# A change to a kernel

A Trainium2 kernel in raw Bass. Each change is traced through the code before it is run; then its result is given, and at the end why.

## The inputs

From the reference program:

~~~python
D_MODEL = 1024
BATCH = 1
SEQ = 1024
DEPTH = 1
GRID_W = 64
CTX_LEN = 256
D_MIX = D_MODEL
D_MLSTM = D_MIX // 2
D_CONV = D_MIX - D_MLSTM
M_HEADS = 4
V_DIM = D_MLSTM // M_HEADS
QK_DIM = V_DIM // 2
D_QK = M_HEADS * QK_DIM
N_GATES = 4 * M_HEADS
CHUNK = 128
CONV_WIDTH = 31
N_EXPERTS = 64
TOP_K = 8
D_EXPERT = D_MODEL // 4
D_SHARED = D_EXPERT
ROUTE_SCALE = 2.5
EXPERT_BLOCK = 128
EPS = 1e-6
IN_SPLITS = (D_QK, 2 * D_QK, 2 * D_QK + D_MLSTM, 2 * D_QK + 2 * D_MLSTM,
             2 * D_QK + 2 * D_MLSTM + N_GATES, 2 * D_QK + 2 * D_MLSTM + N_GATES + D_CONV)
D_IN = 2 * D_QK + 2 * D_MLSTM + N_GATES + 2 * D_CONV
CHUNK_2 = 64
LEFT_CHUNKS = 8
BAND = LEFT_CHUNKS + 1
ATTN_HEADS = 8
HEAD_DIM = 64
D_ATTN = ATTN_HEADS * HEAD_DIM
MAX_REL = 256
REL_FUTURE = CHUNK_2 - 1
N_REL = REL_FUTURE + MAX_REL + 1
D_SSM = D_MODEL // 2
SSM_GROUP = 16
SSM_GROUPS = D_SSM // SSM_GROUP
SSM_STATE = 64
STEP_MIN = 0.001
STEP_MAX = 0.1
N_BRANCH = 2
N_GROUPS = 4
TOP_K_2 = 2
def setup_inputs(seed=0):
    out = dict(first_inputs(seed))
    for name, value in second_inputs(seed + 1).items():
        if name != "x":
            out[name + "_2"] = value
    return out
def setup_inputs(seed=0):
    import zlib
    import numpy as np
    out = dict(_drawn_inputs(seed))
    spreads = {}
    factors = {'conv_ln_b': 2.819,
     'mix_norm_gain_2': 3.657,
     'b_gate_2': 8.0,
     'q_gain_2': 8.0,
     'k_gain_2': 5.985,
     'rel_bias_2': 5.44,
     'ssm_lambda_re_2': 64.0,
     'ssm_log_step_2': 18.887,
     'ssm_b_re_2': 31.728,
     'ssm_b_im_2': 24.624,
     'ssm_c_re_2': 28.848,
     'ssm_c_im_2': 24.952,
     'b_glu_2': 23.275,
     'group_bias_2': 46.705,
     'expert_bias_2': 33.413,
     'ssm_lambda_im_2': 6.289,
     'ffn_norm_gain_2': 4.721}
    for name, (base, spread) in spreads.items():
        noise = np.random.default_rng([zlib.crc32(name.encode()), seed]).standard_normal(out[name].shape)
        drawn = base * np.exp(spread * noise) if base else spread * noise
        out[name] = jnp.asarray(drawn.astype(out[name].dtype))
    for name, factor in factors.items():
        out[name] = (out[name] * factor).astype(out[name].dtype)
    return out
~~~

## The kernel

This version passes the check below. Parts that the changes do not touch are left out, as marked.

~~~python
import math
from contextlib import ExitStack
import concourse.bass as bass
from concourse import mybir
F32 = mybir.dt.float32
F32R = mybir.dt.float32r
I32 = mybir.dt.int32
ACT = mybir.ActivationFunctionType
ALU = mybir.AluOpType
AX_X = mybir.AxisListType.X
P = 128
D = 1024
KD = D // P
# ... lines 14 to 37 left out
        self.sem, self.n = nc.alloc_semaphore(name), 0
# ... lines 39 to 43 left out
    def link(self, eng, ins):
        self.then(ins)
        self.wait(eng)
# ... lines 47 to 50 left out
    s.nc, s.A, s.out = nc, A, out
    sb = lambda name, shape, dt=F32: nc.alloc_sbuf_tensor(name, shape, dt)
    s.psum = nc.alloc_psum_tensor("psum", [P, 8 * 512], F32)
    s.bank = [s.psum[:, i * 512:(i + 1) * 512] for i in range(8)]
    s.ident = sb("ident", [P, P])
# ... lines 56 to 72 left out
    s.act_c = Chain(nc, "act_own")
# ... lines 74 to 80 left out
def sem(s, name):
    s.sems.append(s.nc.alloc_semaphore(name))
    return s.sems[-1]
# ... lines 84 to 87 left out
def here(s):
    return -(-s.nc.sbuf_base // 32) * 32
# ... lines 90 to 95 left out
        sb = lambda n: s.mixer.enter_context(s.nc.sbuf_tensor(n, [P, self.ALL], F32))
        self.ss, self.rs = sb("norm_ss"), sb("norm_rs")
        self.landed = [sem(s, f"norm_landed{i}") for i in range(self.ALL)]
# ... lines 99 to 121 left out
    def inverse(self, dve, part):
        c, half = self.s.dve_c, self.part(part).stop // 2
        dve.wait_ge(self.summed_a, half)
        dve.wait_ge(self.summed_v, half)
        ss = self.columns(self.ss, part)
        c.link(dve, dve.tensor_scalar(ss, ss, 1.0 / D, EPS, ALU.mult, ALU.add))
        dve.reciprocal(ss, ss).then_inc(self.inverted, 1)
    def root(self, act, part):
        act.wait_ge(self.inverted, part + 1)
        act.activation(self.columns(self.rs, part), self.columns(self.ss, part), ACT.Sqrt).then_inc(self.rooted, 1)
# ... lines 132 to 136 left out
        act.activation(self.tile(i), self.tile(i), ACT.Copy, scale=self.rs[:, i:i + 1]).then_inc(self.scaled_a, 1)
# ... lines 138 to 142 left out
        to = s.hcT[:, k, :] if g == 0 else s.hT[:, k, (g - 1) * n:g * n]
# ... lines 144 to 183 left out
    nc, A = s.nc, s.A
# ... lines 185 to 303 left out
        self.s, self.at, self.slots, self.products, self.part, self.gain_row = s, at, slots, products, part, gain_row
        self.product_ready, self.added = sem(s, "ada_product_ready"), sem(s, "ada_added")
        self.ada_in = [sem(s, f"ada_in{i}") for i in range(2)]
        self.rows_in, self.gain_in = sem(s, "ada_rows_in"), [sem(s, f"ada_gain_in{i}") for i in range(2)]
        self.ada_used, self.finished = sem(s, "ada_used"), sem(s, "ada_finished")
    def load(self, pool):
        A, s = self.s.A, self.s
        src = A["w_ada"][0].rearrange("(h k p) n -> h p k n", p=P, h=2)
        for h in range(2):
            c0 = (2 + 3 * h) * D
            pool.dma_start(s.gpost[:, h, :], A["b_ada"][0:1, c0:c0 + D].to_broadcast([P, D])).then_inc(self.rows_in, 16)
        n_gain = 0
        for q in range(2 * self.TILES):
            j, kh = divmod(q, 2)
            if q >= 2:
                self.add(pool, q - 2)
                pool.wait_ge(self.ada_used, q - 1)
            c0 = 2 * D + j * 512
            pool.dma_start(self.slots[q % 2], src[kh][:, :, c0:c0 + 512]).then_inc(self.ada_in[q % 2], 16)
            if kh == 0 and (2 + j // 2) % 3 == 2:
                if n_gain >= 2:
                    pool.wait_ge(self.finished, n_gain - 1)
                name = ("g_post_mix", "g_post_ffn")[n_gain // 2]
                pool.dma_start(self.gain_row[:, j % 2, :], A[name][0:1, (j % 2) * 512:(j % 2) * 512 + 512].to_broadcast([P, 512])).then_inc(self.gain_in[j % 2], 16)
                n_gain += 1
        for q in range(2 * self.TILES - 2, 2 * self.TILES):
            self.add(pool, q)
# ... lines 331 to 342 left out
    def add(self, pool, q):
        j, kh = divmod(q, 2)
        to = self.part[:, j % 2, :]
        if kh == 0 and j >= 2:
            pool.wait_ge(self.tile_done, self.at[j - 2] + 1)
        for k in range(self.KH):
            n = self.KH * q + k
            pool.wait_ge(self.product_ready, n + 1)
            if kh == 0 and k == 0:
                pool.tensor_copy(to, self.products[:, n % 2, :]).then_inc(self.added, 1)
            else:
                pool.wait_ge(self.added, n)
                pool.tensor_tensor(to, to, self.products[:, n % 2, :], ALU.add).then_inc(self.added, 1)
# ... lines 356 to 365 left out
        section, half = 2 + j // 2, j % 2
# ... lines 367 to 392 left out
def stage_project(s):
    nc, A = s.nc, s.A
    plan = project_plan()
    by_act = ("kt", "gb")
    place = []
# ... lines 398 to 400 left out
        place.append(count[kind in by_act])
    first = {kind: min(i for i, p in enumerate(plan) if p[0] == kind) for kind in ("qk", "v", "kt", "gt", "o", "ga", "gb")}
    last_of = {kind: max(i for i, p in enumerate(plan) if p[0] == kind) for kind in ("qk", "v", "kt", "gt", "o", "ga", "gb")}
    gated = [i for i, entry in enumerate(plan) if entry[0] == "ga"]
    with nc.sbuf_tensor("b_gt", [P, 2, N_GT], F32) as b_gt:
        weights, ring, w_ready = s.mixer_weights, s.mixer_weights.ring, s.mixer_weights.ready
# ... lines 407 to 413 left out
        with nc.Block() as block, nc.sbuf_tensor("w_gt", [P, KD, N_GT], F32) as w_gt, \
                nc.sbuf_tensor("ada_part", [P, 2, 512], F32) as part, \
                nc.sbuf_tensor("ada_gain", [P, 2, 512], F32) as gain_row:
# ... lines 417 to 591 left out
        for to, g0 in ((V["LI"], 0), (V["FG"], H1)):
# ... lines 593 to 605 left out
        c.link(act, act.activation(AB, AB, ACT.Exp, scale=-1.0))
        act.activation(AB, AB, ACT.Ln, bias=1.0).then_inc(self.logs_ready, 1)
# ... lines 608 to 666 left out
        self.ring = s.nc.alloc_sbuf_tensor_at("w_ring", [P, 2, KD, 512], F32, offset=self.AT)
        self.w_in = s.A["w_in"][0].rearrange("(k p) n -> p k n", p=P)
        self.ready = {k: sem(s, f"w_{k}_in") for k in ("qk", "v", "gt", "o", "gab0", "gab1")}
    def load(self, sp, slot, c0, name, to=0, n=512):
        for k in range(0, KD, 4):
            sp.dma_start(self.ring[:, slot, k:k + 4, to:to + n], self.w_in[:, k:k + 4, c0:c0 + n]).then_inc(self.ready[name], 16)
# ... lines 673 to 686 left out
    sb = lambda name, shape: s.mixer.enter_context(nc.sbuf_tensor(name, shape, F32))
# ... lines 688 to 702 left out
    pairs = [(j, d, k) for j in range(STEPS) for d in range(2) for k in range(H1 // 2)]
# ... lines 704 to 713 left out
    halves = [(n, m) for n in range(2) for m in range(KC)]
# ... lines 715 to 717 left out
        sb = lambda n, shape: stack.enter_context(nc.sbuf_tensor(n, shape, F32))
# ... lines 719 to 722 left out
        NM_high, NM_low = (sb(f"NM_{n}", [NCOL, P]) for n in ("high", "low"))
        NM4 = [sb(f"NM4_{n}", [NCOL, H1, P]) for n in ("high", "low")]
# ... lines 725 to 943 left out
def stage_mix(s):
# ... lines 945 to 947 left out
    half = lambda u, k: s.bank[4 + 2 * (u % 2) + k // 2][:, (k % 2) * 2 * P:(k % 2 + 1) * 2 * P]
    to_hT = lambda u, k: s.hT[:, k, u * 2 * P:(u + 1) * 2 * P]
    gain = lambda k: s.vec[:, VEC["norm_g"] + k:VEC["norm_g"] + k + 1]
    with nc.Block() as block:
# ... lines 952 to 983 left out
        def _(act):
            act.wait_ge(h_inv, 1)
            act.activation(s.hs[:, :], s.hs[:, :], ACT.Sqrt).then_inc(h_root, 1)
            for u in range(NU):
                for i in (2 * u, 2 * u + 1):
                    n, m = divmod(i, KC)
                    g, b = VEC["conv_ln_g"] + m, VEC["conv_ln_b"] + m
                    s.act_c.then(act.activation(s.hT[:, KD // 2 + m, n * N:(n + 1) * N], s.y[:, m, n * N:(n + 1) * N], ACT.Silu,
                                                scale=s.vec[:, g:g + 1], bias=s.vec[:, b:b + 1]))
# ... lines 993 to 995 left out
class OutNorm:
    LAG = 2
    def __init__(self, s, name, stack, src_T, src_low, w_src, x_src, gain, shift, rows_to, keep, router, src_high=None, post=None, bias_src=None, y=None):
# ... lines 999 to 1002 left out
        sb = lambda n, shape, dt=F32: stack.enter_context(nc.sbuf_tensor(f"{name}_{n}", shape, dt))
        with nc.sbuf_tensor(f"{name}_w_low", [P, KD, D], F32) as self.w_low:
            pass
        self.w, self.w_high = sb("w", [P, KD, D]), sb("w_high", [P, KD, D])
# ... lines 1007 to 1010 left out
        self.gain_row = sb("gain", [P, D])
# ... lines 1012 to 1015 left out
        new = lambda x: sem(s, f"{name}_{x}")
        self.w_in = [new(f"w_in{i}") for i in range(KD // 2)]
        self.b_in, self.x_in, self.w_cut, self.w_ready, self.src_cut = (new(x) for x in ("b_in", "x_in", "w_cut", "w_ready", "src_cut"))
        self.src_ready = new("src_ready")
        self.spread, self.gain_set, self.shift_set = (new(x) for x in ("spread", "gain_set", "shift_set"))
        self.done, self.moved, self.y_summed, self.y_inverted, self.y_rooted, self.y_scaled = (
            new(x) for x in ("done", "moved", "y_summed", "y_inverted", "y_rooted", "y_scaled"))
        self.added = [new(f"added_{x}") for x in ("v", "p")]
        self.x_summed, self.x_inverted, self.x_rooted, self.scaled = (new(x) for x in ("x_summed", "x_inverted", "x_rooted", "scaled"))
# ... lines 1025 to 1035 left out
    split = staticmethod(lambda x: x.rearrange("p (q k) -> p k q", k=KD))
# ... lines 1037 to 1072 left out
    def products(self, pe, i, ks):
        R = self.R
        t, n = divmod(i, 2)
        to = self.s.bank[i % 4]
        rows, cols = slice(t * P, (t + 1) * P), slice(n * 512, (n + 1) * 512)
# ... lines 1078 to 1082 left out
    def turn(self, pe, t):
        s = self.s
        if self.router.raw:
            self.wait_x(pe, t)
            rows = s.x[:, t, :]
        else:
            self.wait_normed(pe, t)
            rows = self.y[:, t % self.SLOTS, :]
# ... lines 1091 to 1105 left out
    def tensor(self, pe):
# ... lines 1107 to 1119 left out
        def half(i):
# ... lines 1121 to 1154 left out
    def scalar(self, act):
# ... lines 1156 to 1177 left out
        def root(sums, inverted, rooted, t):
            act.wait_ge(inverted, t + 1)
            act.activation(sums[:, t:t + 1], sums[:, t:t + 1], ACT.Sqrt).then_inc(rooted, 1)
        def sum_x(t):
            self.wait_x(act, t)
            if self.post is not None:
                act.wait_ge(self.y_summed, t + 1)
            elif t >= 1:
                act.wait_ge(self.x_summed, t)
            act.activation(self.sq[:, :], s.x[:, t, :], ACT.Square, accum_out=self.sums[:, t:t + 1]).then_inc(self.x_summed, 1)
# ... lines 1188 to 1234 left out
    def add(self, eng, t):
        if t < 2:
            eng.wait_ge(self.x_in, 16 * NT)
        eng.wait_ge(self.y_scaled, t + 1)
        x = self.s.x[:, t, :]
        eng.tensor_tensor(x, x, self.y[:, t % self.SLOTS, :], ALU.add).then_inc(self.added[t % 2], 1)
# ... lines 1241 to 1246 left out
    def take(self, dve, t):
        s = self.s
        for i in (2 * t, 2 * t + 1):
            dve.wait_ge(self.done, i + 1)
            if i % 2 == 0 and t >= self.SLOTS and self.post is not None:
                dve.wait_ge(self.turned, 2 * (t - self.SLOTS + 1))
                dve.wait_ge(self.stored[t % self.SLOTS], 16 * (t // self.SLOTS))
            cols = slice((i % 2) * 512, (i % 2) * 512 + 512)
            other = self.b[:, cols] if self.post is not None else s.x[:, t, cols]
            to = self.y[:, t % self.SLOTS, cols] if self.post is not None else s.x[:, t, cols]
            dve.tensor_tensor(to, s.bank[i % 4], other, ALU.add).then_inc(self.moved, 1)
    def inverse(self, dve, sums, summed, inverted, t):
        one = sums[:, t:t + 1]
        dve.wait_ge(summed, t + 1)
        self.s.dve_c.link(dve, dve.tensor_scalar(one, one, 1.0 / D, EPS, ALU.mult, ALU.add))
        dve.reciprocal(one, one).then_inc(inverted, 1)
# ... lines 1263 to 1340 left out
class Moe:
    def __init__(self, s, name, E, K, F, direct, acc=None, second=None):
# ... lines 1343 to 1345 left out
        self.rows = nc.dram_tensor(f"{name}_rows", (T, D), F32, kind="Internal").ap()
        self.acc = nc.dram_tensor(f"{name}_acc", (T, D), F32, kind="Internal").ap() if acc is None else acc
        self.accs = [self.acc] if second is None else [self.acc, second]
# ... lines 1349 to 1353 left out
        self.follow, self.first_rows = None, None
# ... lines 1355 to 1358 left out
        self.raw_at = -(-s.nc.sbuf_base // 32) * 32
        self.raw = []
# ... lines 1361 to 1364 left out
        self.low = nc.alloc_sbuf_tensor_at(f"{name}_low", [P, self.RAW * 6144], F32, offset=self.raw_at)
        self.high = nc.alloc_sbuf_tensor_at(f"{name}_high", [P, self.HIGH * 4096], F32, offset=s.x_at)
        self.high_down = nc.alloc_sbuf_tensor_at(f"{name}_high_down", [P, self.RAW * 2048], F32, offset=s.x_at + self.HIGH * 4096 * 4)
        self.w_high, self.w_low = sem(s, f"{name}_w_high"), sem(s, f"{name}_w_low")
# ... lines 1369 to 1374 left out
    LANDING_AT = 221120
# ... lines 1376 to 1381 left out
    def cut_high(self, act, e, r, ep):
        act.wait_ge(self.gu_in[r], 32 * (ep + 1))
        for part in (self.GATE, self.UP):
            at = (r % 2) * 4096 + part.start
            act.activation(self.high[:, at:at + 2048].bitcast(F32R), self.raw[r][:, part], ACT.Copy).then_inc(self.w_high, 1)
        act.wait_ge(self.dn_in[r], 16 * (ep + 1))
        act.activation(self.high_down[:, r * 2048:(r + 1) * 2048].bitcast(F32R), self.raw[r][:, self.DOWN], ACT.Copy).then_inc(self.w_high, 1)
    def cut_low(self, dve, e, r, i):
        part = (self.GATE, self.UP, self.DOWN)[i]
        at = r * 6144 + part.start
        hi = self.high_down[:, r * 2048:(r + 1) * 2048] if i == 2 else self.high[:, (r % 2) * 4096 + part.start:(r % 2) * 4096 + part.stop]
        dve.wait_ge(self.w_high, 3 * e + i + 1)
        dve.tensor_tensor(self.low[:, at:at + 2048].bitcast(F32R), self.raw[r][:, part], hi, ALU.subtract).then_inc(self.w_low, 1)
    def add_slot(self, s, r):
        self.raw.append(self.buffers.enter_context(s.nc.sbuf_tensor(f"{self.name}_raw{r}", [P, 6144], F32)))
    def load_gate_up(self, sp, e, r):
        for part, src in zip((self.GATE, self.UP), self.sources):
            sp.dma_start(self.raw[r][:, part], src[bass.ds(e, 1), :, :].rearrange("o (p k) f -> p (o k f)", p=P)).then_inc(self.gu_in[r], 16)
    def load_down(self, sp, e, r):
        sp.dma_start(self.raw[r][:, self.DOWN].rearrange("p (k d) -> p k d", d=D),
                     self.sources[2][bass.ds(e, 1), :, :].rearrange("o (k p) d -> p (o k) d", p=P)).then_inc(self.dn_in[r], 16)
    def load(self, sp, e, r):
        self.load_gate_up(sp, e, r)
# ... lines 1405 to 1416 stand in the diff
    def load_x(self, sp):
        for t in range(self.TILES):
            sp.dma_start(self.s.x[:, t, :], self.x_src[t * P:(t + 1) * P, :]).then_inc(self.x_landed, 16)
    def wait(self, sp):
        for h in range(2):
            sp.wait_ge(self.landed[h], 16)
        sp.wait_ge(self.x_landed, 16 * self.TILES)
class Router1:
    HALF = NT // 2
    raw = False
# ... lines 1427 to 1429 left out
        self.s, self.mo, E = s, mo, mo.E
# ... lines 1431 to 1434 left out
    def hold(self, stack):
        E = self.mo.E
        sb = lambda n, shape: stack.enter_context(self.s.nc.sbuf_tensor(n, shape, F32))
# ... lines 1438 to 1441 left out
    def load(self, sp):
        A = self.s.A
        sp.dma_start(self.w[:, :, :], A["w_router"][0].rearrange("(p k) e -> p k e", p=P)).then_inc(self.w_in, 16)
        sp.dma_start(self.b[:, :], A["b_router"][0:1, :].to_broadcast([P, self.mo.E])).then_inc(self.w_in, 16)
# ... lines 1446 to 1503 left out
def stage_dispatch(s, mo, gate, mask, start, idx, row_w, side=None):
# ... lines 1505 to 1511 left out
    with ExitStack() as stack:
        sb = lambda n, shape, dt=F32: stack.enter_context(nc.sbuf_tensor(f"{name}_{n}", shape, dt))
        key, blocks, before = sb("key", [P, NT, E]), sb("blocks", [P, E]), sb("before", [P, NT + 1, E])
# ... lines 1515 to 1517 left out
        place, of_block = sb("place", [P, R]), sb("of_block", [P, R])
        weight, weight_high, weight_low = sb("weight", [P, R]), sb("weight_high", [P, R]), sb("weight_low", [P, R])
        found, value = sb("found", [P, R, E]), sb("value", [P, R, 3, NB])
        here, in_block = sb("here", [P, R, P]), sb("in_block", [P, R, NB])
# ... lines 1522 to 1564 left out
                def add(q):
                    pe.wait_ge(direct_ready, q + 1)
                    for j in range(R):
                        last = pe.matmul(lists, F(here[:, j, :]), F(value[:, j, :, :].rearrange("p c b -> p (c b)")),
                                         start=(q == 0 and j == 0), stop=(q == CHUNKS - 1 and j == R - 1 and not TL))
                    last.then_inc(direct_used, 1)
# ... lines 1571 to 1697 left out
def stage_experts(s, mo, start, idx, row_w):
# ... lines 1699 to 1702 left out
    with ExitStack() as stack:
        sb = lambda n, shape, dt=F32: stack.enter_context(nc.sbuf_tensor(f"{name}_{n}", shape, dt))
        for r in range(2, mo.RAW):
# ... lines 1706 to 1716 stand in the diff
        gu_done, silu_ready, hid_ready, hid_turned = (sem(s, f"{name}_{x}") for x in ("gu_done", "silu_ready", "hid_ready", "hid_turned"))
        hh_ready, hl_ready, down_done, y_ready = (sem(s, f"{name}_{x}") for x in ("hh_ready", "hl_ready", "down_done", "y_ready"))
# ... lines 1719 to 1728 left out
        def experts(eng, one):
            with eng.Fori(0, E // 4 - 1) as ep:
                end = None
                for b in range(4):
                    end = one(4 * ep + b, b, ep, False, end)
            end = None
            for b in range(4):
                end = one(E - 4 + b, b, E // 4 - 1, b == 3, end)
        with nc.Block() as block:
            @block.sync
            def _(sp):
# ... lines 1740 to 1746 left out
                        sp.wait_ge(down_done, after + 1 + HEAD)
                        mo.load_down(sp, 4 * ep + b, b)
# ... lines 1749 to 1759 stand in the diff
                    pool.wait_ge(gathered[q], 16 * n)
                    pool.sem_inc(rows_in, 1)
                def free_y(q, n):
                    pool.wait_ge(added[q], 16 * n)
                    pool.sem_inc(y_free, 1)
                def scatter(c, q, ready, n):
                    pool.tensor_copy(is_now[q][:, :], idx[:, bass.ds(c, 1)]).then_inc(is_set, 1)
                    pool.wait_ge(is_set, c + 1)
                    pool.wait_ge(y_ready, ready)
                    if len(mo.accs) == 1:
                        pool.wait_ge(added[1 - q], 16 * n)
# ... lines 1771 to 1784 left out
                end = first_block(pool, E)
                pairs = end >> 1
# ... lines 1787 to 1861 left out
            def _(act):
                def take(g, i):
                    act.wait_ge(turned, 2 * g + i + 1)
                    act.activation(R(xg_high[:, 4 * i:4 * i + 4, :]), bx[i].rearrange("p (k n) -> p k n", k=4), ACT.Copy).then_inc(xh_ready, 1)
# ... lines 1866 to 1889 left out
                take(0, 1)
                act.activation(y_blk[:, :].rearrange("p (a n) -> p a n", n=P), s.ones[:, :].rearrange("p (o n) -> p o n", o=1).to_broadcast([P, 2 * D // P, P]),
                               ACT.Copy, scale=0.0).then_inc(y_zero, 1)
                act.wait_ge(banks_zero, 2)
                act.wait_ge(y_zero, 1)
                experts(act, expert)
# ... lines 1896 to 1902 stand in the diff
                    dve.wait_ge(xh_ready, 2 * g + i + 1)
                    k = slice(4 * i, 4 * i + 4)
                    dve.tensor_tensor(R(xg_low[:, k, :]), bx[i].rearrange("p (k n) -> p k n", k=4), xg_high[:, k, :], ALU.subtract).then_inc(xl_ready, 1)
                def place(g):
                    dve.wait_ge(rows_in, g + 1)
                    dve.wait_ge(turned, 2 * g)
                    dve.tensor_copy(xg[:, :], landing[:, bass.ds((g & 1) * D, D)]).then_inc(moved, 1)
                def take_hidden(g):
                    dve.wait_ge(hh_ready, g + 1)
                    dve.tensor_tensor(R(hid_low[:, :, :]), bh[:, 0:F].rearrange("p (k n) -> p k n", k=KF), hid_high[:, :, :], ALU.subtract).then_inc(hl_ready, 1)
# ... lines 1913 to 1930 left out
                dve.tensor_copy(xg[:, :], landing[:, 0:D]).then_inc(moved, 1)
                dve.memset(bh, 0.0).then_inc(banks_zero, 1)
                take(0, 0)
                take(0, 1)
                dve.memset(both_y, 0.0).then_inc(banks_zero, 1)
# ... lines 1936 to 1941 stand in the diff
    HALF = NT
    EARLY = HALF + 2
    def __init__(self, s, mo):
        self.s, self.mo = s, mo
# ... lines 1946 to 1949 left out
        self.stored = [sem(s, f"sh_stored{i}") for i in range(self.Y)]
# ... lines 1951 to 1955 left out
        A = self.s.A
# ... lines 1957 to 1971 left out
        for slot in range(self.Y):
# ... lines 1973 to 2009 left out
    def place(self, i):
        t, n = divmod(i, 2)
        return self.y[:, t % self.Y, n * 512:(n + 1) * 512], self.s.bank[6 + i % 2]
    def move_act(self, act, i):
        to, bank = self.place(i)
# ... lines 2015 to 2018 left out
        to, bank = self.place(i)
# ... lines 2020 to 2023 left out
    nc, A = s.nc, s.A
    mo = Moe(s, "moe1", E1, TOP1, F1, 4, second=s.second_sum)
    gain, shift = (lambda k: s.mod[:, 3, k, 0:1]), (lambda k: s.mod[:, 2, k, 0:1])
    x_kept = nc.dram_tensor("x1_kept", (T, D), F32, kind="Internal").ap()
    mo.follow = s.first_weights = FirstWeights(s, x_kept)
    router = Router1(s, mo)
    mo.first_rows = router.shared
# ... lines 2031 to 2053 left out
GG = GRP // 2
# ... lines 2055 to 2060 left out
class RelativeBias:
# ... lines 2062 to 2065 left out
        self.at = here(s)
# ... lines 2067 to 2069 left out
    def load(self, sp):
        sp.dma_start(self.row[:, self.LO:self.LO + N_REL], self.s.A["rel_bias_2"][0]).then_inc(self.rel_in, 16)
# ... lines 2072 to 2090 left out
class SsmParameters:
# ... lines 2092 to 2094 left out
        sb = lambda name, shape: stack.enter_context(s.nc.sbuf_tensor(name, shape, F32))
# ... lines 2096 to 2121 left out
    def add(self, dve, o, a, b):
        self.s.dve_c.link(dve, dve.tensor_tensor(o, a, b, ALU.add))
# ... lines 2124 to 2161 left out
    def load(self, sp):
        A = self.s.A
        sp.dma_start(self.lam[:, 0, :], A["ssm_lambda_re_2"][0].rearrange("(g two) p -> g (two p)", two=2)).then_inc(self.ins, 16)
        sp.dma_start(self.lam[:, 1, :], A["ssm_lambda_im_2"][0].rearrange("(g two) p -> g (two p)", two=2)).then_inc(self.ins, 16)
        sp.dma_start(self.step2[:, :], A["ssm_log_step_2"][0].rearrange("(g two) -> g two", two=2)).then_inc(self.ins, 16)
        for r, n in enumerate(("ssm_b_re_2", "ssm_b_im_2")):
            sp.dma_start(self.B[:, r, :, :], A[n][0].rearrange("(g two) p c -> (two p) g c", two=2)).then_inc(self.b_in, 16)
        for r, n in enumerate(("ssm_c_re_2", "ssm_c_im_2")):
            src = A[n][0].rearrange("(g two) c p -> g c two p", two=2)
            for g in range(GG):
                q = (g % 8) * SG
                sp.dma_start(self.X[q:q + SG, 2 * r + g // 8, :].rearrange("c (two p) -> c two p", two=2), src[g]).then_inc(self.c_in, 16)
# ... lines 2174 to 2266 left out
class BlockEntry:
    Y = 4
    def __init__(self, s, stack, acc, keep, qk_T, qk_at, v_tok, wide_at, ssm, bias):
        self.s, self.acc, self.keep, self.ssm, self.bias = s, acc, keep, ssm, bias
# ... lines 2271 to 2274 left out
        at = here(s)
        self.ring = stack.enter_context(nc.sbuf_tensor("w2_ring", [P, 2, KD, 512], F32))
        self.w_low = nc.alloc_sbuf_tensor_at("w2_low", [P, 2, KD, 512], F32, offset=at)
        self.ss = stack.enter_context(nc.sbuf_tensor("qk_ss", [P, 2, NT * H2], F32))
# ... lines 2279 to 2285 stand in the diff
        self.y = v_tok[:, :, :].rearrange("p t n -> p (t n)").rearrange("p (a n) -> p a n", a=self.Y)
        spare = ssm.ES.rearrange("p g n -> p (g n)")
        self.gain_row, self.y_junk, self.x_junk = spare[:, 0:D], spare[:, D:2 * D], s.gpost[:, 0, :]
        self.post = s.gpost[:, 1, :]
        self.sums = stack.enter_context(nc.sbuf_tensor("entry_sums", [P, 2, NT], F32))
# ... lines 2291 to 2297 stand in the diff
        self.y_summed, self.y_inverted, self.y_rooted, self.y_scaled = (new(f"y_{x}") for x in ("summed", "inverted", "rooted", "scaled"))
        self.x_summed, self.x_inverted, self.x_rooted, self.x_normed = (new(f"x_{x}") for x in ("summed", "inverted", "rooted", "normed"))
        self.added = new("added")
        self.tile_turned, self.h_ready, self.h_low_ready = new("tile_turned"), new("h_ready"), new("h_low_ready")
        self.w_cut, self.w_ready = new("w_cut"), new("w_ready")
        self.done, self.copied_v, self.copied_a, self.squared, self.reduced = (new(x) for x in ("done", "copied_v", "copied_a", "squared", "reduced"))
# ... lines 2304 to 2311 left out
    def wait_added(self, eng, t):
        eng.wait_ge(self.added, t + 1)
    def slot(self, t):
        return self.y[:, t % self.Y, :]
    def sync(self, sp):
# ... lines 2317 to 2337 stand in the diff
            if t == 5:
                sp.wait_ge(self.joined, self.Y)
                load_weights(1)
        self.bias.load(sp)
        self.bias.store(sp)
# ... lines 2343 to 2352 left out
    def turn_tile(self, pe, t):
# ... lines 2354 to 2357 left out
        for k in range(KD):
            last = pe.transpose(s.bank[4 + 2 * (t % 2) + k // 4][:, (k % 4) * P:(k % 4 + 1) * P], self.slot(t)[:, k * P:(k + 1) * P], s.ident[:, :])
            if k % 4 == 3:
                last.then_inc(self.tile_turned, 1)
    def product(self, pe, g, t):
        s, R = self.s, self.R
        i, rows = g * NT + t, slice(t * P, (t + 1) * P)
        to = s.bank[i % 4]
# ... lines 2366 to 2373 stand in the diff
            w_high, w_low = R(self.w_high[g][:, k, :]), R(self.w_cut_low[g][:, k, :])
            pe.matmul(to, x_high, w_high, start=(k == 0), stop=False)
            pe.matmul(to, x_high, w_low, start=False, stop=False)
            last = pe.matmul(to, x_low, w_high, start=False, stop=(k == KD - 1))
        last.then_inc(self.done, 1)
    def tensor(self, pe):
# ... lines 2380 to 2390 left out
        for i in range(16):
# ... lines 2392 to 2396 left out
            for t in range(4):
                last = pe.transpose(s.bank[4 + i % 4][:, t * P:(t + 1) * P], self.toks[g][:, n * 4 + t, m * P:(m + 1) * P], s.ident[:, :])
# ... lines 2399 to 2405 stand in the diff
            self.wait_copied(pool, g * NT + t)
            if i >= 2:
# ... lines 2408 to 2411 left out
    def add(self, eng, t):
        if t >= FirstWeights.TILES:
            eng.wait_ge(self.x_in[t], 16)
        eng.wait_ge(self.y_scaled, t + 1)
        x = self.s.x[:, t, :]
# ... lines 2417 to 2424 stand in the diff
    def copy_act(self, act, i):
        act.wait_ge(self.done, i + 1)
# ... lines 2427 to 2429 left out
        act.activation(self.toks[g][:, t, :], self.s.bank[i % 4], ACT.Copy).then_inc(self.copied_a, 1)
    def scalar(self, act):
        s, R, sums = self.s, self.R, self.sums
        def sum_y(t):
            if t < self.Y:
                act.wait_ge(self.joined, t + 1)
            else:
                act.wait_ge(self.acc_all[t % self.Y], 16)
            act.wait_ge(self.y_summed, t + 1)
            act.activation(self.y_junk, self.slot(t), ACT.Square, accum_out=sums[:, 0, t:t + 1]).then_inc(self.y_summed, 1)
        def root(which, t, inverted, rooted):
            act.wait_ge(inverted, t + 1)
            one = sums[:, which, t:t + 1]
            act.activation(one, one, ACT.Sqrt).then_inc(rooted, 1)
        def sum_x(t):
            self.wait_added(act, t)
            if t >= 1:
                act.wait_ge(self.x_summed, t)
            act.activation(self.x_junk, s.x[:, t, :], ACT.Square, accum_out=sums[:, 1, t:t + 1]).then_inc(self.x_summed, 1)
            act.dma_start(self.keep[t * P:(t + 1) * P, :], s.x[:, t, :]).then_inc(self.kept[t], 16)
        def take(t):
            for h in range(2):
                act.wait_ge(self.tile_turned, 2 * t + h + 1)
# ... lines 2453 to 2466 stand in the diff
            if t < NT:
                sum_y(t)
            if t - 2 < NT:
                take(t - 2)
            if t < NT:
                root(0, t, self.y_inverted, self.y_rooted)
# ... lines 2473 to 2493 left out
        for i in range(1, 16, 2):
            g, m, n = i // 8, (i % 8) // 2, i % 2
            act.wait_ge(self.turned, i + 1)
            act.activation(self.qk_T[g][:, m, n * 512:(n + 1) * 512], s.bank[4 + i % 4], ACT.Copy,
                           scale=s.gain_q[:, :] if g == 0 else s.vec2[:, 17:18]).then_inc(self.moved_a, 1)
    def vector(self, dve):
        s, R, sums, ssm = self.s, self.R, self.sums, self.ssm
        c = s.dve_c
        def inverse(which, t, summed, inverted):
            one = sums[:, which, t:t + 1]
            dve.wait_ge(summed, t + 2 - which)
            c.link(dve, dve.tensor_scalar(one, one, 1.0 / D, EPS, ALU.mult, ALU.add))
            dve.reciprocal(one, one).then_inc(inverted, 1)
        def scale(t):
            dve.wait_ge(self.y_rooted, t + 1)
            dve.scalar_tensor_tensor(self.slot(t), self.slot(t), sums[:, 0, t:t + 1], self.post, ALU.mult, ALU.mult).then_inc(self.y_scaled, 1)
        def norm(t):
            if t == 0:
                dve.wait_ge(self.gain_in, 16)
            dve.wait_ge(self.x_rooted, t + 1)
            self.wait_added(dve, t)
            dve.scalar_tensor_tensor(self.slot(t), s.x[:, t, :], sums[:, 1, t:t + 1], self.gain_row, ALU.mult, ALU.mult).then_inc(self.x_normed, 1)
        def take(t):
            for h in range(2):
                dve.wait_ge(self.h_ready, 2 * t + h + 1)
                part = (slice(None), slice(4 * h, 4 * h + 4), slice(t * P, (t + 1) * P))
# ... lines 2520 to 2531 stand in the diff
        def copy(i):
# ... lines 2533 to 2545 left out
        def norm_heads(g):
            dve.wait_ge(self.rooted, 1)
            flat = self.toks[g].rearrange("p a b -> p (a b)").rearrange("p (a e) -> p a e", e=HD)
            r = self.ss[:, g, :].rearrange("p (a o) -> p a o", o=1).to_broadcast([P, NT * H2, HD])
            dve.tensor_tensor(flat, flat, r, ALU.mult).then_inc(self.normed, 1)
        def restore(t):
# ... lines 2552 to 2571 stand in the diff
        self.add(dve, 2)
        for t in range(3, NT + 2):
            if t < NT:
                inverse(0, t, self.y_summed, self.y_inverted)
# ... lines 2576 to 2640 left out
        self.s, self.qT, self.kT, self.v_tok, self.bias, self.yT = s, qT, kT, v_tok, bias, yT
        sb = lambda name, shape: stack.enter_context(s.nc.sbuf_tensor(name, shape, F32))
# ... lines 2643 to 2802 left out
def stage_attention(s, qT, kT, v_tok, bias, yT, ssm):
    with ExitStack() as stack:
        at = Attention(s, stack, qT, kT, v_tok, bias, yT)
# ... lines 2806 to 2819 left out
def attention2(s, yT, yT_at, ssm, acc, keep):
    nc = s.nc
    s.gain_q_set = sem(s, "gain_q_set")
    with ExitStack() as ctx:
        sb = lambda name, shape: ctx.enter_context(nc.sbuf_tensor(name, shape, F32))
# ... lines 2825 to 2827 left out
        bias = RelativeBias(s, ctx)
# ... lines 2829 to 2836 left out
def stage_ssm(s, t, yT, br):
    nc, A = s.nc, s.A
# ... lines 2839 to 2844 left out
    Y = [x.rearrange("p (t n) -> p t n", t=L2) for x in u_half]
# ... lines 2846 to 2857 left out
    half = lambda b: slice(b * GG // 2, (b + 1) * GG // 2)
# ... lines 2859 to 3154 left out
        sb = lambda name, shape: ctx.enter_context(nc.sbuf_tensor(name, shape, F32))
# ... lines 3156 to 3163 left out
        nc, A = s.nc, s.A
        self.s, self.y = s, (yaT, ysT)
        self.y_low = (nc.alloc_sbuf_tensor_at("yaT_low", [P, 4, T], F32, offset=yaT_at), s.x_cut[:, 4:8, :])
        self.at = at
        place = lambda name, shape, skip: nc.alloc_sbuf_tensor_at(name, shape, F32, offset=at + skip)
# ... lines 3169 to 3174 left out
    def load(self, sp, u):
        q, c0 = u % 2, (u % KD) * P
        sp.dma_start(self.wb[:, q], self.wb_src[:, :, c0:c0 + P]).then_inc(self.wb_in[q], 16)
        for b in range(2):
            sp.dma_start(self.w[:, q, :, b, :], self.w_src[:, :, C2_GATE + b * D + c0:C2_GATE + b * D + c0 + P]).then_inc(self.w_in[q], 16)
def stage_branches(s, br, mT):
# ... lines 3181 to 3183 left out
    with nc.sbuf_tensor("wb_room", [P, 2, KD, P], F32), nc.sbuf_tensor("wb_high", [P, 2, KD, P], F32) as wb_high, \
            nc.sbuf_tensor("h_high", [P, KD, HALF], F32) as h_high, nc.sbuf_tensor("y_high", [P, 2, 4, HALF], F32) as y_high, \
            nc.sbuf_tensor("gw_high", [P, 2, KD, 2, P], F32) as w_high, \
            nc.sbuf_tensor("branch_sig", [P, 2, 2, 512], F32) as sig, nc.sbuf_tensor("branch_tmp", [P, 2, 512], F32) as tmp:
        done, sigged, merged, h_free = (sem(s, f"n_{x}") for x in ("done", "sigged", "merged", "h_free"))
        wb_cut, wb_ready, w_cut, w_ready = (sem(s, f"n_{x}") for x in ("wb_cut", "wb_ready", "w_cut", "w_ready"))
# ... lines 3190 to 3336 left out
    def load(self, sp):
        A, w, b, NL, w_in = self.s.A, self.w, self.b, self.NL, self.w_in
        sp.dma_start(w[:, :, 0:NG2], A["w_group_router_2"][0].rearrange("(k p) e -> p k e", p=P)).then_inc(w_in, 16)
        sp.dma_start(w[:, :, NG2:NL], A["w_expert_router_2"][0].rearrange("(k p) e -> p k e", p=P)).then_inc(w_in, 16)
        sp.dma_start(b[:, 0:NG2], A["group_bias_2"].to_broadcast([P, NG2])).then_inc(w_in, 16)
        sp.dma_start(b[:, NG2:NL], A["expert_bias_2"].to_broadcast([P, E2])).then_inc(w_in, 16)
# ... lines 3343 to 3346 left out
    def place(self, t):
        return self.s.bank[7 if t in range(*self.BATCHES[7]) else 6][:, t * self.NL:(t + 1) * self.NL]
# ... lines 3349 to 3444 left out
def block2(s, acc):
    nc, A = s.nc, s.A
    x_kept = nc.dram_tensor("x2_kept", (T, D), F32, kind="Internal").ap()
    with ExitStack() as merged:
# ... lines 3449 to 3456 left out
        with nc.sbuf_tensor("mT_cut", [P, KD, T], F32) as mT_cut:
# ... lines 3458 to 3489 left out
~~~

## The check

Each version is built for the chip and then run in the instruction-level simulator with its race detector on. The run must end, and the outputs must be finite and agree with the reference within bounds. A version can fail by a data race, a semaphore race, a deadlock, NaN or inf, wrong values, a read of memory that it has not written, or a refusal by the build. The simulator fills memory that was never written with NaN and refuses most reads of bytes that still belong to an earlier tile. The race detector takes semaphore waits and drains, with what follows from them, as order. Queue order serves between TensorE's matmuls and transposes, except in the row-tile case below; on another engine it does not order a compute instruction's write after an earlier compute instruction's read, whatever the distance. It also counts as data races, when nothing orders them, two engines on one PSUM bank and 32-partition quadrant, reads included; two matmuls from different row tiles of one tiling mode into one bank and quadrant; and two Pool instructions in which different Q7 cores both read or both write the same 16 partitions, the cores being counted from each operand's start partition. A wait on an engine's compute instruction covers its earlier compute instructions. Most reads of SBUF or PSUM bytes last written under another tensor's name are refused, padding included.

## Change 1, to the kernel above

~~~diff
--- before.py
+++ after.py
@@ -1405,12 +1405,34 @@
         self.load_down(sp, e, r)
 class FirstWeights:
     TILES = NT // 2
+    SUMS = 4
+    HIGH_AT, SUMS_AT, SECOND_AT = 194816, 154880, 211200
     def __init__(self, s, x_src):
         self.s, self.x_src, self.landed, self.x_landed = s, x_src, [sem(s, f"w2_first_in{h}") for h in range(2)], sem(s, "x2_in")
-    def load(self, sp, at):
+        self.cut, self.split = sem(s, "w2_first_cut"), sem(s, "w2_first_split")
+        self.sums_in = [s.nc.alloc_semaphore(f"sums_in{t}") for t in range(self.SUMS)]
+    def place(self, at):
+        nc = self.s.nc
+        self.raw = nc.alloc_sbuf_tensor_at("w2_first", [P, KD, 512], F32, offset=at)
+        self.low = nc.alloc_sbuf_tensor_at("w2_first_low", [P, KD, 512], F32, offset=at)
+        self.high = nc.alloc_sbuf_tensor_at("w2_first_high", [P, KD, 512], F32, offset=self.HIGH_AT)
+        self.first_sums = nc.alloc_sbuf_tensor_at("first_sums", [P, self.SUMS, D], F32, offset=self.SUMS_AT)
+        self.second_sums = nc.alloc_sbuf_tensor_at("second_sums", [P, self.SUMS, D], F32, offset=self.SECOND_AT)
+    def cut_high(self, act, h):
+        act.wait_ge(self.landed[h], 16)
+        half = slice(4 * h, 4 * h + 4)
+        act.activation(self.high[:, half, :].bitcast(F32R), self.raw[:, half, :], ACT.Copy).then_inc(self.cut, 1)
+    def cut_low(self, dve, h):
+        dve.wait_ge(self.cut, h + 1)
+        half = slice(4 * h, 4 * h + 4)
+        dve.tensor_tensor(self.low[:, half, :].bitcast(F32R), self.raw[:, half, :], self.high[:, half, :], ALU.subtract).then_inc(self.split, 1)
+    def load_sums(self, sp, accs):
+        for t in range(self.SUMS):
+            rows = slice(t * P, (t + 1) * P)
+            sp.dma_start(self.first_sums[:, t, :], accs[0][rows, :]).then_inc(self.sums_in[t], 16)
+            sp.dma_start(self.second_sums[:, t, :], accs[1][rows, :]).then_inc(self.sums_in[t], 16)
+    def load(self, sp):
         s = self.s
-        self.raw = s.nc.alloc_sbuf_tensor_at("w2_first", [P, KD, 512], F32, offset=at)
-        self.low = s.nc.alloc_sbuf_tensor_at("w2_first_low", [P, KD, 512], F32, offset=at)
         w_src = s.A["w_in_2"][0].rearrange("(k p) n -> p k n", p=P)
         for h in range(2):
             sp.dma_start(self.raw[:, 4 * h:4 * h + 4, :], w_src[:, 4 * h:4 * h + 4, 0:512]).then_inc(self.landed[h], 16)
@@ -1706,11 +1728,15 @@
             mo.add_slot(s, r)
         raw, RAW = mo.raw, mo.RAW
         low, high, high_down, landing = mo.low, mo.high, mo.high_down, mo.landing
-        xg, y_blk = sb("xg", [P, D]), sb("y_blk", [P, 2 * D])
+        is_now = [sb(f"is_now{q}", [P, 1], I32) for q in range(2)]
+        xg = sb("xg", [P, D])
+        y_blk = nc.alloc_sbuf_tensor_at(f"{name}_y_blk", [P, 2 * D], F32, offset=mo.LANDING_AT - 8 * D)
         xg_high, xg_low = sb("xg_high", [P, KD, P]), sb("xg_low", [P, KD, P])
         silu, hid = sb("silu", [P, F]), sb("hid", [P, F])
         hid_high, hid_low = sb("hid_high", [P, KF, P]), sb("hid_low", [P, KF, P])
-        is_now = [sb(f"is_now{q}", [P, 1], I32) for q in range(2)]
+        assert here(s) <= mo.LANDING_AT - 8 * D
+        if mo.follow:
+            mo.follow.place(mo.raw_at)
         gathered, added = mo.gathered, [sem(s, f"{name}_added{q}") for q in range(2)]
         rows_in, moved, y_free = (sem(s, f"{name}_{n}") for n in ("rows_in", "rows_moved", "y_free"))
         turned, xh_ready, xl_ready = (sem(s, f"{name}_{x}") for x in ("turned", "xh_ready", "xl_ready"))
@@ -1749,11 +1775,15 @@
                 if mo.follow:
                     after = first_block(sp, E - RAW + 1)
                     sp.wait_ge(down_done, after + 1 + HEAD)
-                    mo.follow.load(sp, mo.raw_at)
+                    mo.follow.load(sp)
                     end = first_block(sp, E)
                     sp.wait_ge(gu_done, end + HEAD)
                     mo.follow.load_x(sp)
                     mo.follow.wait(sp)
+                    pairs = end >> 1
+                    sp.wait_ge(added[0], 16 * (pairs + 3))
+                    sp.wait_ge(added[1], 16 * (pairs + 2))
+                    mo.follow.load_sums(sp, mo.accs)
             @block.gpsimd
             def _(pool):
                 def landed(q, n):
@@ -1896,7 +1926,14 @@
                 end = first_block(act, E)
                 weigh(end)
                 take_hidden(end)
+                if mo.follow:
+                    act.wait_ge(moved, end + 2)
+                    act.wait_ge(xl_ready, 2 * (end + 1))
+                    mo.follow.cut_high(act, 0)
                 weigh(end + 1)
+                if mo.follow:
+                    mo.follow.cut_high(act, 1)
+                    s.act_c.link(act, act.activation(xg[:, 0:1], s.ident[:, 0:1], ACT.Sqrt))
             @block.vector
             def _(dve):
                 def take(g, i):
@@ -1936,6 +1973,9 @@
                 place(1)
                 experts(dve, expert)
                 take_hidden(first_block(dve, E))
+                if mo.follow:
+                    for h in range(2):
+                        mo.follow.cut_low(dve, h)
 class Shared:
     KF, Y = F1 // P, 4
     CUTS = (11, 13)
@@ -2279,7 +2319,9 @@
         whole = bias.tile[:, :, :].rearrange("p h n -> p (h n)")
         self.h_high = nc.alloc_sbuf_tensor_at("h2_high", [P, KD, T], F32, offset=qk_at)
         high = lambda x, to: nc.alloc_sbuf_tensor_at(f"w2_high_{x}", [P, KD, 512], F32, offset=to)
-        self.w_high = (high("q", at), high("k", bias.at), high("v", wide_at))
+        first = s.first_weights
+        assert at == first.HIGH_AT and first.SECOND_AT == at + 16 * D
+        self.w_high = (first.high, high("k", bias.at), high("v", wide_at))
         self.w_raw = (s.first_weights.raw[:, :, :], self.ring[:, 1], self.ring[:, 0])
         self.w_cut_low = (s.first_weights.low[:, :, :], self.w_low[:, 1], self.w_low[:, 0])
         self.sq = whole[:, KD * 512:KD * 512 + 1024].rearrange("p (a n) -> p a n", a=2)
@@ -2291,7 +2333,7 @@
         new = lambda x: sem(s, f"a_{x}")
         self.gain_in, self.ring_in = new("gain_in"), [None] + [[new(f"ring_in{g}{h}") for h in range(2)] for g in (1, 2)]
         self.second = self.ring[:, 1].rearrange("p k n -> p (k n)").rearrange("p (t n) -> p t n", t=self.Y)
-        self.second_in, self.joined = [new(f"second_in{t}") for t in range(self.Y)], new("joined")
+        self.joined = new("joined")
         self.acc_all = [new(f"acc_all{i}") for i in range(self.Y)]
         self.acc_in, self.x_in = [new(f"acc_in{i}") for i in range(self.Y)], [new(f"x_in{t}") for t in range(NT)]
         self.kept = [new(f"kept{t}") for t in range(NT)]
@@ -2317,21 +2359,14 @@
         s, A = self.s, self.s.A
         w_src = A["w_in_2"][0].rearrange("(k p) n -> p k n", p=P)
         def load_acc(t):
-            if t >= self.Y:
-                sp.wait_ge(self.tile_turned, 2 * (t - self.Y + 1))
+            sp.wait_ge(self.tile_turned, 2 * (t - self.Y + 1))
             sp.dma_start(self.slot(t), self.acc[0][t * P:(t + 1) * P, :]).then_inc(self.acc_in[t % self.Y], 16)
         def load_x(t):
             sp.dma_start(s.x[:, t, :], s.first_weights.x_src[t * P:(t + 1) * P, :]).then_inc(self.x_in[t], 16)
         def load_weights(g):
             for h in range(2):
                 sp.dma_start(self.w_raw[g][:, 4 * h:4 * h + 4, :], w_src[:, 4 * h:4 * h + 4, g * 512:(g + 1) * 512]).then_inc(self.ring_in[g][h], 16)
-        def load_second(t):
-            sp.dma_start(self.second[:, t, :], self.acc[1][t * P:(t + 1) * P, :]).then_inc(self.second_in[t], 16)
-        for t in range(self.Y):
-            load_acc(t)
-            load_second(t)
-            if t == 1:
-                sp.dma_start(self.gain_row, A["mix_norm_gain_2"][0:1, :].to_broadcast([P, D])).then_inc(self.gain_in, 16)
+        sp.dma_start(self.gain_row, A["mix_norm_gain_2"][0:1, :].to_broadcast([P, D])).then_inc(self.gain_in, 16)
         for t in range(self.Y, NT):
             load_x(t)
             load_acc(t)
@@ -2366,8 +2401,8 @@
         if i >= 4:
             self.wait_copied(pe, i - 4)
         for k in range(KD):
-            if t == 0 and k % 4 == 0:
-                pe.wait_ge(self.w_ready, 2 * g + k // 4 + 1)
+            if g and t == 0 and k % 4 == 0:
+                pe.wait_ge(self.w_ready, 2 * (g - 1) + k // 4 + 1)
             if g == 0 and k % 4 == 0:
                 pe.wait_ge(self.h_low_ready, 2 * t + k // 4 + 1)
             x_high, x_low = R(self.h_high[:, k, rows]), R(s.hT_cut[:, k, rows])
@@ -2399,7 +2434,7 @@
             last.then_inc(self.turned, 1)
     def gpsimd(self, pool):
         for t in range(self.Y, NT):
-            pool.wait_ge(self.acc_in[t % self.Y], 16 * (t // self.Y + 1))
+            pool.wait_ge(self.acc_in[t % self.Y], 16 * (t // self.Y))
             pool.dma_start(self.slot(t), self.acc[1][t * P:(t + 1) * P, :], accum_op=ALU.add).then_inc(self.acc_all[t % self.Y], 16)
         for i in range(2 * NT):
             t, g = divmod(i, 2)
@@ -2417,8 +2452,7 @@
         eng.tensor_tensor(x, x, self.slot(t), ALU.add).then_inc(self.added, 1)
     def cut_weights(self, act, g):
         for h in range(2):
-            if g:
-                act.wait_ge(self.ring_in[g][h], 16)
+            act.wait_ge(self.ring_in[g][h], 16)
             if g == 2:
                 act.wait_ge(self.done, NT)
             act.activation(self.R(self.w_high[g][:, 4 * h:4 * h + 4, :]), self.w_raw[g][:, 4 * h:4 * h + 4, :], ACT.Copy).then_inc(self.w_cut, 1)
@@ -2453,14 +2487,14 @@
                 act.activation(R(self.h_high[:, 4 * h:4 * h + 4, t * P:(t + 1) * P]),
                                s.bank[4 + 2 * (t % 2) + h].rearrange("p (k q) -> p k q", k=4), ACT.Copy).then_inc(self.h_ready, 1)
         act.activation(self.y_junk[:, 0:1], s.ident[:, 0:1], ACT.Sqrt).then_inc(self.y_summed, 1)
-        self.cut_weights(act, 0)
         for t in range(2):
             sum_y(t)
             root(0, t, self.y_inverted, self.y_rooted)
-        for t in range(2):
-            sum_x(t)
-            root(1, t, self.x_inverted, self.x_rooted)
+        sum_x(0)
+        root(1, 0, self.x_inverted, self.x_rooted)
         take(0)
+        sum_x(1)
+        root(1, 1, self.x_inverted, self.x_rooted)
         sum_y(2)
         root(0, 2, self.y_inverted, self.y_rooted)
         for t in range(3, NT + 4):
@@ -2520,12 +2554,11 @@
                 dve.tensor_tensor(R(s.hT_cut[part]), s.bank[4 + 2 * (t % 2) + h].rearrange("p (k q) -> p k q", k=4), self.h_high[part],
                                   ALU.subtract).then_inc(self.h_low_ready, 1)
         def join(t):
-            dve.wait_ge(self.acc_in[t], 16)
-            dve.wait_ge(self.second_in[t], 16)
+            dve.wait_ge(s.first_weights.sums_in[t], 32)
             dve.tensor_tensor(self.slot(t), self.slot(t), self.second[:, t, :], ALU.add).then_inc(self.joined, 1)
-        def low_weights(g, halves=(0, 1)):
-            for h in halves:
-                dve.wait_ge(self.w_cut, 2 * g + h + 1)
+        def low_weights(g):
+            for h in range(2):
+                dve.wait_ge(self.w_cut, 2 * (g - 1) + h + 1)
                 half = slice(4 * h, 4 * h + 4)
                 dve.tensor_tensor(R(self.w_cut_low[g][:, half, :]), self.w_raw[g][:, half, :], self.w_high[g][:, half, :],
                                   ALU.subtract).then_inc(self.w_ready, 1)
@@ -2552,20 +2585,20 @@
             dve.wait_ge(self.done, 2 * NT + t + 1)
             rows = slice(t * P, (t + 1) * P)
             dve.tensor_tensor(s.hT[:, :, rows], s.hT_cut[:, :, rows], self.h_high[:, :, rows], ALU.add).then_inc(self.restored, 1)
-        low_weights(0, (0,))
         join(0)
         join(1)
-        for t in range(2):
-            inverse(0, t, self.y_summed, self.y_inverted)
-            scale(t)
-            self.add(dve, t)
+        inverse(0, 0, self.y_summed, self.y_inverted)
+        scale(0)
+        self.add(dve, 0)
+        inverse(0, 1, self.y_summed, self.y_inverted)
+        scale(1)
         inverse(1, 0, self.x_summed, self.x_inverted)
         norm(0)
-        low_weights(0, (1,))
+        self.add(dve, 1)
+        join(2)
+        take(0)
         inverse(1, 1, self.x_summed, self.x_inverted)
-        join(2)
         norm(1)
-        take(0)
         inverse(0, 2, self.y_summed, self.y_inverted)
         join(3)
         scale(2)
~~~

### Trace

1. Hunks in the diff's order.
 - FirstWeights: gains `HIGH_AT`, `SUMS_AT`, `SECOND_AT`, semaphores `cut`, `split`, `sums_in[0..3]`, five fixed-address tensors in `place`, the cuts `cut_high` and `cut_low`, and `load_sums`.
 - stage_experts allocations: `is_now` moves ahead of `xg`; `y_blk` is fixed at `LANDING_AT - 8 * D`; an assert is added; `place` is called.
 - sync queue: `load(sp)` loses its address; waits on `added[0]`, `added[1]`, then `load_sums`.
 - scalar queue: waits on `moved` and `xl_ready`, two `cut_high`, one Sqrt on `xg[:, 0:1]`.
 - vector queue: two `cut_low` at the end.
 - BlockEntry constructor: an address assert; `w_high[0]` becomes `first.high`; `second_in` goes.
 - BlockEntry.sync: the first four `load_acc` and all `load_second` go; the gain load stays.
 - product: no `w_ready` wait for g = 0, counts shifted by two for g = 1, 2.
 - gpsimd: `acc_in` count lowered by 16.
 - cut_weights and low_weights: g = 0 dropped.
 - scalar and vector openings: tiles 0 to 2 reordered; `join` waits on `sums_in[t]` for 32.

2. Address sums. `w2_first_high` is 8 * 512 * 4 = 16384 bytes, 194816 to 211200. `second_sums` is 4 * 1024 * 4 = 16384 bytes, 211200 to 227584. `first_sums` is 154880 to 171264. `y_blk` is 221120 - 8192 = 212928 to 221120. All lie below 224 KiB = 229376. The entry assert `first.SECOND_AT == at + 16 * D` gives 194816 + 16384 = 211200, so `second_sums` is meant to sit exactly on `ring[:, 1]`, since `ring[:, 0]` takes 8 * 512 * 4 bytes. Closed as arithmetic.

3. Does `second_sums` overwrite live bytes in the expert stage? It covers `y_blk` and most of the landing area. The sync queue first waits `added[0]` for 16 * (pairs + 3) and `added[1]` for 16 * (pairs + 2). These include scatter completions, and a completed scatter has finished reading `y_blk`. The exact number of scatters is in left-out lines, so the tail count is not shown. The scalar `moved >= end + 2` wait is on another queue; scatter completions sit behind `y_ready`. No fault is shown by the printed lines.

4. Are the weight cuts ordered? `cut_high` waits `landed[h]` for 16, one DMA per half, so all 16 increments are needed. `cut_low` waits `cut` for h + 1, then subtracts `high` from `raw` into `low`, same address as `raw`, elementwise in place. Each half is 4 * 512 * 4 = 8192 bytes. The scalar engine's read of `raw` is finished at that wait. The operands are all SBUF and FP32/FP32R, legal for ScalarE and VectorE. Closed by `dve.wait_ge(self.cut, h + 1)`.

5. Does `high` trample `xg_high`, `xg_low`, `hid_high`? Half 0 covers 194816 to 203008 and half 1 covers 203008 to 211200. Half 0 follows `take_hidden(end)`, plus waits for `xl_ready` at 2 * (end + 1). Initial trips: `moved` 1, takes 0 at `xl_ready` 2, `place(1)` at `moved` 2. One take and one place per block then gives end + 2 and 2 * (end + 1), so both counts match the last trip. Half 1 follows `weigh(end + 1)`. The start of `xg` depends on `raw_at`, whose value cannot be formed, so whether the `xg[:, 0:1]` Sqrt lies outside `high` is not decided here.

6. Names of the weight reads. Product reads `R(self.w_high[g][:, k, :])` with `w_high[0] = first.high`, written by `cut_high` as `w2_first_high`. `w_cut_low[0]` is `first_weights.low`, written by `cut_low` as `w2_first_low`. Both are the same tensor objects across the stages, so these reads go under the writing name. Dropping the g = 0 wait relies on the earlier block ending first. For g = 1, `2 * (g - 1) + k // 4 + 1` asks 1 then 2; for g = 2 it asks 3 then 4; low_weights now makes 4 increments. Closed.

7. Names of the sums. The same test applies to `join`, now the first reader: `dve.tensor_tensor(self.slot(t), self.slot(t), self.second[:, t, :], ALU.add)`. `slot(t)` is `self.y[:, t % self.Y, :]`, and the printed constructor line is `self.y = v_tok[:, :, :].rearrange(...)`, a view of `v_tok`. `self.second` is `self.ring[:, 1].rearrange(...)`, a view of `w2_ring`. Neither line is altered by the diff.

8. Who writes those bytes before `join(0)`? Before the change, `load_acc(0)` wrote `self.slot(0)` under `v_tok`, and `load_second(0)` wrote `self.second[:, 0, :]` under `w2_ring`. Both are removed: `load_second` is deleted and the remaining loop is `for t in range(self.Y, NT)`. The replacement is `sp.dma_start(self.first_sums[:, t, :], ...)` and `sp.dma_start(self.second_sums[:, t, :], ...)`, tensors named `first_sums` and `second_sums`. `sums_in[0]` reaches 32 and the wait passes.

9. Could the reads still be under the right name? `self.first_sums` and `self.second_sums` are used only in `place` and `load_sums`; no printed line of BlockEntry reads them. At t = 0, `self.second[:, 0, :]` covers 211200 to 215296, last written as `second_sums` by the assert of step 2, but read as `w2_ring`. `slot(0)` is read as `v_tok`; if `v_tok` starts at 154880 its bytes were last written as `first_sums`, and otherwise the new loads did not write them at all. The check refuses a read like this one, of bytes last written under another tensor's name, equal addresses notwithstanding. The ordering semaphore does not help. This is a definite failure at `join(0)`.

10. Remaining places. Pool waits 16 * (t // 4) = 16 for t = 4 to 7, matching one `load_acc` per slot. `load_acc(4)` waits `tile_turned` 2, both halves of tile 0. On the opening order, VectorE does `add(0)`, which frees `sum_x(0)`; ScalarE then roots, VectorE does `norm(0)`, PE turns tile 0, ScalarE `take(0)` precedes VectorE `take(0)`, and `add(dve, 1)` already came before. No cycle. Each `sums_in[t]` takes two DMAs and is waited only at the full 32, which agrees with the Trainium skill's DMA page that only the full count means landed.

11. Forecast. The undecided matters are the `added` tail count and the `xg` column. The certain fault is step 9: on every schedule the first `join` reads bytes as `w2_ring` (and `v_tok`) that were last written as `second_sums` (and `first_sums`). The version is expected to stop with a refused read of another tensor's data.

Verdict before the run: it reads memory that it has not written, or goes out of bounds (chance of passing: 5 in 100).

### Result

The version read memory that it had not written, or went out of bounds.

~~~text
RuntimeError: Attempt to read data for sbuf tensor v2_tok (id: 151) accessed memory that's potentially conflicting with
  - first_sums_5544 (line 1419, 
~~~

## Trying a fix

Step 9 found this fault. The message's `v2_tok` (id 151) is the slot operand of `join`; `first_sums_5544`, line 1419, is the allocation in `place`; the text is cut there. The `w2_ring` operand repeats the slip with `second_sums`. Both reads need the names that `load_sums` wrote.

~~~diff
--- before.py
+++ after.py
@@ -2556,5 +2556,6 @@
         def join(t):
             dve.wait_ge(s.first_weights.sums_in[t], 32)
-            dve.tensor_tensor(self.slot(t), self.slot(t), self.second[:, t, :], ALU.add).then_inc(self.joined, 1)
+            first = s.first_weights
+            dve.tensor_tensor(self.slot(t), first.first_sums[:, t, :], first.second_sums[:, t, :], ALU.add).then_inc(self.joined, 1)
         def low_weights(g):
             for h in range(2):
~~~

`join` now reads `first_sums` and `second_sums` under their written names and stores the sum as `v2_tok`, which `sum_y` and `scale` read. No count or space changes. The main risk is that the start of `v2_tok` is not printed: if it is not exactly 154880, a slot could cover a later input. The message shows only an overlap. The unprinted tail of scatter counts could also hide a second fault. Chance of passing: 82 in 100.

The patched version passed the check.

The run confirms that `join` passes once it reads `first_sums` and `second_sums`; the patched version was not run on a chip. The second operand's bytes are the same as before, and likely the first's too, since the start of `v2_tok` is not printed, so the patch likely only matches names for the check. It adds no wait and takes back no part of the change. `self.second` has no printed use left. The `w2_ring` half was not tested alone.

## Why change 1 failed

The deciding rule comes from the check: most reads of bytes last written under another tensor's name are refused, this one among them, and a semaphore wait does not change that. Before the change, the first four `load_acc` and all `load_second` wrote the bytes under the names that `join` reads, and so protected the same line. A chip has no tensor names: likely only the checker objects.

The trace in hindsight. The forecast was right, and step 9 decided it. One clause is too strong: step 9's "otherwise the new loads did not write them at all" leaves out a `v_tok` that starts elsewhere and still overlaps `first_sums`. Step 9 left open whether `v_tok` starts at 154880; the message settles only the overlap. No run shows the `w2_ring` refusal, and the patched version lacks that read. Step 5's "One take and one place per block" rested on left-out loop bodies, and its `xg` column doubt and step 3's tail count of `added` rested on left-out lines as well. The patched version keeps those lines and passes, so the check found no fault there.

To carry over. When a change moves the loads of a buffer into new tensors placed over old ones, check each later read for the name it uses: matching addresses and a correct semaphore wait do not satisfy a check that refuses most reads of bytes last written under another name.
